# A change to a kernel

A Trainium2 kernel in raw Bass. Each change is traced through the code before it is run; then its result is given, and at the end why.

## The inputs

From the reference program:

~~~python
D_MODEL = 1024
BATCH = 1
SEQ = 512
DEPTH = 2
GRID_W = 64
CTX_LEN = 256
HEAD_DIM = 64
ROPE_THETA = 10000.0
EPS = 1e-6
Q_BLOCK = 128
A_Q_HEADS = 8
A_KV_HEADS = 2
A_WIDTH = A_Q_HEADS * HEAD_DIM
A_KV_WIDTH = A_KV_HEADS * HEAD_DIM
B_WIDTH = D_MODEL // 2
B_WINDOWS = (2, 4, 8, 16)
B_GROUPS = len(B_WINDOWS)
B_GROUP_W = B_WIDTH // B_GROUPS
EVEN_IN = A_WIDTH + 2 * A_KV_WIDTH + B_WIDTH
EVEN_MIX = A_WIDTH + B_WIDTH
C_Q_HEADS = 16
C_KV_HEADS = 4
C_WIDTH = C_Q_HEADS * HEAD_DIM
C_KV_WIDTH = C_KV_HEADS * HEAD_DIM
ODD_IN = C_WIDTH + 2 * C_KV_WIDTH
WINDOW = 128
N_SIDE = WINDOW // Q_BLOCK
BAND_BLOCKS = 2 * N_SIDE + 1
BAND_LEN = BAND_BLOCKS * Q_BLOCK
FFN_HIDDEN = int(math.ceil(8 * D_MODEL / 3 / 256)) * 256
N_EVEN = (DEPTH + 1) // 2
N_ODD = DEPTH // 2
NORM_EPS = 1e-6
A_HEADS = 8
A_NOPE = 64
A_ROPE = 32
A_KV_RANK = 128
A_V_DIM = 64
A_SCALE = (A_NOPE + A_ROPE) ** -0.5
IDX_HEADS = 8
IDX_DIM = 64
TOPK_MAX = 256
B_HEADS = 4
B_QK_DIM = 64
C_HEADS = 16
def setup_inputs(seed=0):
    out = dict(first_inputs(seed))
    for name, value in second_inputs(seed + 1).items():
        if name != "x":
            out[name + "_2"] = value
    return out
def setup_inputs(seed=0):
    import zlib
    import numpy as np
    out = dict(_drawn_inputs(seed))
    spreads = {}
    factors = {'g_pre_mix': 2.685,
     'we_q_gain': 8.0,
     'we_k_gain': 8.0,
     'wo_sink': 64.0,
     'norm_mix_2': 6.447,
     'norm_ffn_2': 6.014,
     'norm_final_2': 8.096,
     'ev_kv_gain_2': 8.0,
     'ev_lambda_2': 7.579,
     'ev_subln_2': 8.0,
     'od_cmp_pe_2': 4.639}
    for name, (base, spread) in spreads.items():
        noise = np.random.default_rng([zlib.crc32(name.encode()), seed]).standard_normal(out[name].shape)
        drawn = base * np.exp(spread * noise) if base else spread * noise
        out[name] = __import__('jax').numpy.asarray(drawn.astype(out[name].dtype))
    for name, factor in factors.items():
        out[name] = (out[name] * factor).astype(out[name].dtype)
    return out
~~~

## The kernel

This version passes the check below. Parts that the changes do not touch are left out, as marked.

~~~python
import math
from contextlib import ExitStack, contextmanager
import numpy as np
import concourse.bass as bass
from concourse import mybir
F32 = mybir.dt.float32
F32R = mybir.dt.float32r
BF16 = mybir.dt.bfloat16
ALU = mybir.AluOpType
ACT = mybir.ActivationFunctionType
AX = mybir.AxisListType
P = 128
D = 1024
DC = D // P
SEQ = 512
CTX = 256
TOK = SEQ + CTX
QT = SEQ // P
HD = 64
# ... lines 20 to 40 left out
    def __init__(self, eng, sem):
        self.eng, self.sem, self.n, self.i, self.per, self.base = eng, sem, 0, None, 0, 0
# ... lines 43 to 48 left out
    def link(self, ins):
        self.eng.wait_ge(self.sem, self.mark(ins))
# ... lines 51 to 63 left out
    def __init__(self, nc, ctx):
        self.nc, self.ctx, self.total = nc, ctx, {}
        self.sems = {}
        self.counted = []
        self.slab_count = 0
        self.side_in = 0
        self.base0 = -(-nc.sbuf_base // 64) * 64
        self.stages = []
        self.row_uses = {}
# ... lines 73 to 77 left out
    def reserve(self, name, n):
        self.sem(name)
        if name not in self.counted:
            self.counted.append(name)
            self.total[name] = 1
        base = self.total[name]
        self.total[name] = base + n
        return base
# ... lines 86 to 90 left out
    def at(self, name, shape, dt, offset):
        return self.nc.alloc_sbuf_tensor_at(name, shape, dt, offset=self.base0 + offset)
# ... lines 93 to 95 left out
    def __init__(self, kit):
        self.kit = kit
        self.prev = self.next = None
        kit.stages.append(self)
# ... lines 100 to 103 left out
    def vector(self, dve, chain):
        pass
    def scalar(self, act, chain):
        pass
    def gpsimd(self, pool, chain):
        pass
class Start(Stage):
    def __init__(self, kit):
        super().__init__(kit)
        kit.reserve("w_lo_ready", 2)
        kit.reserve("slab_mm", 2)
        kit.reserve("psum_free0", 1)
        kit.reserve("psum_free1", 1)
        kit.reserve("o_free", 2)
    def gpsimd(self, pool, chain):
        k = self.kit
        ahead = {"w_lo_ready": 2, "slab_mm": 2, "psum_free0": 1, "psum_free1": 1, "o_free": 2}
        for name in k.counted:
            pool.sem_inc(k.sems[name], 1 + ahead.get(name, 0))
class Pre:
    def __init__(self, kit, cols, shift, groups, hi, lo, twice=False):
        self.kit, self.cols, self.shift, self.groups, self.hi, self.lo, self.twice = kit, cols, shift, groups, hi, lo, twice
        self.T = groups[-1][1]
        self.shift_at = (SEQ, TOK + 2) if twice else (self.T,)
        self.b = {n: kit.reserve(n, c) for n, c in (("pre_hi", DC), ("pre_lo", DC), ("mean_ready", 1), ("r_ready", 1))}
# ... lines 129 to 146 left out
        at = slice(c, c + 1) if isinstance(c, int) else bass.ds(c, 1)
# ... lines 148 to 152 left out
        at = slice(c, c + 1) if isinstance(c, int) else bass.ds(c, 1)
# ... lines 154 to 163 left out
    def __init__(self, kit, w, cols_in, x_in, consts_in, rest_in, masks):
        super().__init__(kit)
        self.w, self.cols_in, self.x_in, self.consts_in, self.rest_in, self.masks = w, cols_in, x_in, consts_in, rest_in, masks
        for name in ("cols_in", "x_in", "consts_in", "rest_in", "silu_0", "silu_c", "mod_mm", "mod_row", "mod_turn", "mod_done", "x_sq", "x_acc"):
            kit.sem(name)
        for c in range(DC):
            kit.sem(f"mod_in{c}")
        self.pre = Pre(kit, kit.scale_mix[:, 0], kit.shift_mix[:, 0], X_CTX, kit.h_hi, kit.h_lo)
# ... lines 172 to 175 left out
        for dst, src in self.cols_in:
            sp.dma_start(dst, src).then_inc(k.sems["cols_in"], 16)
        chunk(0)
        for dst, src in self.x_in:
# ... lines 180 to 182 left out
        for dst, src in self.consts_in:
# ... lines 184 to 187 left out
        for dst, src in self.rest_in:
# ... lines 189 to 195 left out
    def gpsimd(self, pool, chain):
        k = self.kit
        pool.memset(k.silu_c[:], 0.0).then_inc(k.sems["silu_0"], 1)
        self.next.first_low(pool)
# ... lines 200 to 246 left out
        tiles = lambda t: t[:, 0:self.TILES, :].rearrange("p (j b) m -> p j b m", b=4)
# ... lines 248 to 256 left out
    part = ("shift_mix", "scale_mix", "gate_mix", "shift_ffn", "scale_ffn", "gate_ffn").index(name)
    gain = (None, 0, 1, None, 2, 3)[part]
    dst = (k.shift_mix, k.scale_mix, k.gate_mix, k.shift_ffn, k.scale_ffn, k.gate_ffn)[part]
# ... lines 260 to 269 left out
    def __init__(self, kit, w, first, count, per, groups, parts, gated=False):
        self.kit, self.w, self.first, self.per, self.groups, self.parts = kit, w, first, per, groups, parts
# ... lines 272 to 303 left out
        at = slice(self.first, self.first + self.turns * self.per)
# ... lines 305 to 324 left out
    chain.link(act.activation(out, mean, ACT.Ln, bias=k.eps[:, 0:1]))
    return act.activation(out, out, ACT.Exp, scale=-0.5)
class Gate(Stage):
    def __init__(self, kit, groups, cols, norm_cols, shift, hi, lo, twice=False):
        super().__init__(kit)
        self.groups, self.cols, self.T = groups, cols, groups[-1][1]
        kit.stages[-2].feed(self)
        self.b = {n: kit.reserve(n, c) for n, c in (("y_mean", 1), ("y_rstd", 1), ("gate_t", DC), ("gate_x", DC), ("sq_ready", DC), ("sq_used", DC - 1))}
        self.pre = Pre(kit, norm_cols, shift, groups, hi, lo, twice)
# ... lines 334 to 369 left out
    def __init__(self, kit, src, cols, dst):
        super().__init__(kit)
        self.src, self.cols, self.dst, self.T = src, cols, dst, SEQ
        kit.stages[-2].feed(self)
        self.b = {n: kit.reserve(n, 1) for n in ("y_mean", "y_rstd")}
    def scalar(self, act, chain):
        k, r = self.kit, flat(self.kit.ps[:, 6:8])[:, :self.T]
        act.wait_ge(k.sems["y_mean"], self.b["y_mean"] + 1)
        inverse_root(act, chain, k, r, r).then_inc(k.sems["y_rstd"], 1)
    def vector(self, dve, chain):
        k, b, T = self.kit, self.b, self.T
        r = flat(k.ps[:, 6:8])
        dve.wait_ge(k.sems["y_rstd"], b["y_rstd"] + 1)
        for c in range(DC):
            dve.scalar_tensor_tensor(self.dst[:, c], self.src[:, c, 0:T], self.cols[:, 0, c:c + 1], r[:, 0:T], ALU.mult, ALU.mult)
class Linear(Stage):
    def __init__(self, kit, w, hi, lo, groups, mode, dst=None, segs=None, rows=None, norm=None, post=None, tiles=None, close=False, latent=()):
# ... lines 387 to 390 left out
        self.order, self.beside, self.latent, self.to = tiles, None, latent, None
        self.feeds = False
        self.w, self.hi, self.lo, self.mode, self.dst = w, hi, lo, mode, dst
# ... lines 394 to 427 left out
    def feed(self, to=None):
        self.feeds, self.to = True, to
# ... lines 430 to 476 left out
        dst, src = self.tile(m), self.main(s).unsqueeze(1)
# ... lines 478 to 647 left out
    def products(self, pe):
# ... lines 649 to 672 left out
        if isinstance(a, Split):
            def wait(part, c):
                if c in a.chunks and part == 0:
                    pe.wait_ge(k.sems["split_hi"], a.b + a.chunks.index(c) + 1)
                if c in a.chunks and part == 1:
                    pe.wait_ge(k.sems["split_lo"], a.b_lo + a.chunks.index(c) + 1)
# ... lines 679 to 777 left out
class Rope(Stage):
    def __init__(self, kit, t, m0, m1, rot, table, hi=None, lo=None, lo0=0, T=SEQ):
        super().__init__(kit)
        self.t, self.m0, self.n, self.rot, self.table = t, m0, m1 - m0, rot, table
        self.hi, self.lo, self.lo0, self.T = hi, lo, lo0, T
# ... lines 783 to 787 left out
    def turns(self, eng, body, chain=None, per=0):
# ... lines 789 to 795 left out
    def at(self, m, first=None):
        first = self.m0 if first is None else first
        return bass.ds(m + first, 1) if not isinstance(m, int) else slice(first + m, first + m + 1)
# ... lines 799 to 801 left out
    def tensor(self, pe):
        k = self.kit
        def body(m, e):
            self.before(pe, "rot_sum", self.b_a, m, 2)
            pe.matmul(k.ps[:, e % 2, :], self.rot, self.t[:, self.at(m), 0:SEQ], start=True, stop=True).then_inc(k.sems["rot_mm"], 1)
        self.turns(pe, body)
    def gpsimd(self, pool, chain):
        k = self.kit
        def body(m, e):
            self.before(pool, "rot_sum", self.b_a, m, 2)
            pool.tensor_tensor(k.rot_c[:, e % 2, :].unsqueeze(1), self.t[:, self.at(m), 0:SEQ], self.table[:, 0, :].unsqueeze(1), ALU.mult).then_inc(k.sems["rot_cos"], 1)
        self.turns(pool, body)
    def scalar(self, act, chain):
# ... lines 815 to 817 left out
        def body(m, e):
# ... lines 819 to 822 left out
            act.activation(self.hi[:, self.at(m), 0:T], k.rot_q[:, e % 2, 0:T].unsqueeze(1), ACT.Copy).then_inc(k.sems["rot_hi"], 1)
        self.turns(act, body, chain if T > SEQ else None, 1)
    def vector(self, dve, chain):
        k, T = self.kit, self.T
        def low(m, e):
            dve.wait_ge(k.sems["rot_hi"], m + (self.b_h + 1))
            dve.tensor_tensor(self.lo[:, self.at(m, self.lo0), 0:T], k.rot_q[:, e % 2, 0:T].unsqueeze(1), self.hi[:, self.at(m), 0:T].bitcast(F32),
                              ALU.subtract).then_inc(k.sems["rot_done"], 1)
        def body(m, e):
# ... lines 832 to 834 left out
            dve.wait_ge(k.sems["rot_cos"], m + (self.b_c + 1))
            if self.lo is None:
                dve.tensor_tensor(self.t[:, self.at(m), 0:SEQ], k.rot_s[:].unsqueeze(1), k.rot_c[:, e % 2, :].unsqueeze(1), ALU.add).then_inc(k.sems["rot_sum"], 1)
            else:
                self.before(dve, "rot_done", self.b_d, m, 2)
                dve.tensor_tensor(k.rot_q[:, e % 2, 0:SEQ], k.rot_s[:], k.rot_c[:, e % 2, :], ALU.add).then_inc(k.sems["rot_sum"], 1)
# ... lines 841 to 857 left out
class RopeBeside:
    BANKS = (4, 5, 6)
    def __init__(self, kit, linear, rot, table, rot_c, tiles):
        self.kit, self.linear, self.rot, self.table, self.rot_c = kit, linear, rot, table, rot_c
        self.tiles = tiles
        linear.attach(self)
        self.b = {name: kit.reserve(name, len(tiles)) for name in ("rot_mm", "rot_cos", "rot_sum", "rot_done")}
        self.b["rot_hi"] = kit.reserve("rot_hi", sum("lo" in tile for tile in tiles))
    def at(self, s):
        for n, tile in enumerate(self.tiles):
            if tile["slab"] == s:
                return n
        return None
    def count(self, name, n):
        return self.kit.sems[name], self.b[name] + n
    def split_no(self, n):
        return sum("lo" in tile for tile in self.tiles[:n + 1])
    def bank(self, n):
        return self.kit.ps[:, self.BANKS[n % len(self.BANKS)], :]
    def src(self, n):
        return self.linear.tile(self.tiles[n]["slab"])[:, 0, 0:SEQ]
    def is_out(self, eng, s):
        eng.wait_ge(self.kit.sems["tile_out"], self.linear.b_out + s + 1)
    def tensor(self, pe, m):
# ... lines 882 to 885 left out
        if n >= len(self.BANKS):
            pe.wait_ge(*self.count("rot_done", n - len(self.BANKS) + 1))
        pe.matmul(self.bank(n), self.tiles[n].get("rot", self.rot), self.src(n), start=True, stop=True).then_inc(self.kit.sems["rot_mm"], 1)
    def gpsimd(self, pool, m):
        n = self.at(m - 2)
        if n is None:
            return
        self.is_out(pool, m - 2)
        if n >= 2:
            pool.wait_ge(*self.count("rot_sum", n - 1))
        pool.tensor_tensor(self.rot_c[:, n % 2, :], self.src(n), self.tiles[n].get("table", self.table)[:, 0, :], ALU.mult).then_inc(self.kit.sems["rot_cos"], 1)
    def vector(self, dve, chain, m):
        S = self.kit.sems
        n = self.at(m - 2)
        if n is not None:
            tile = self.tiles[n]
            if "lo" in tile:
                dve.wait_ge(*self.count("rot_hi", self.split_no(n)))
                if tile["hi"].shape[-1] > SEQ:
                    dve.tensor_tensor(tile["lo"][:, SEQ:], self.linear.tile(m - 2)[:, 0, SEQ:], tile["hi"][:, SEQ:].bitcast(F32), ALU.subtract)
                dve.tensor_tensor(tile["lo"][:, 0:SEQ], self.bank(n), tile["hi"][:, 0:SEQ].bitcast(F32), ALU.subtract).then_inc(S["rot_done"], 1)
            else:
                dve.wait_ge(*self.count("rot_sum", n + 1))
                dve.sem_inc(S["rot_done"], 1)
        n = self.at(m - 1)
        if n is not None:
            tile = self.tiles[n]
            dve.wait_ge(*self.count("rot_mm", n + 1))
            chain.link(dve.tensor_tensor(self.bank(n), self.bank(n), tile.get("table", self.table)[:, 1, :], ALU.mult))
            dve.wait_ge(*self.count("rot_cos", n + 1))
            dve.tensor_tensor(self.bank(n) if "lo" in tile else self.src(n), self.bank(n), self.rot_c[:, n % 2, :], ALU.add).then_inc(S["rot_sum"], 1)
    def scalar(self, act, chain, m):
        n = self.at(m - 3)
        if n is None or "lo" not in self.tiles[n]:
# ... lines 920 to 922 left out
        if "plain" in tile:
            act.activation(tile["plain"], self.bank(n), ACT.Copy)
        if tile["hi"].shape[-1] > SEQ:
            act.activation(tile["hi"][:, SEQ:], self.linear.tile(m - 3)[:, 0, SEQ:], ACT.Copy)
# ... lines 927 to 935 stand in the diff
        k, v = self.kit, m - 1 - self.first_v
        if v < 0:
            return
        self.is_out(pe, m - 1)
        for n, (j, t0, t1) in enumerate(self.BATCHES):
            if j != v:
                continue
            if n >= 1:
                pe.wait_ge(k.sems["v_tok_in"], self.b_tok + n)
# ... lines 945 to 953 stand in the diff
            if j == v:
                dve.wait_ge(k.sems["v_turned"], self.b_turned + n + 1)
                dve.tensor_copy(self.v_tok[:, t0:t1, j * P:(j + 1) * P], k.ps[:, 7, 0:(t1 - t0) * P].rearrange("p (t c) -> p t c", c=P)).then_inc(k.sems["v_tok_in"], 1)
class CompressBeside(RopeBeside):
    BANKS = (4, 5)
    GATES, MAIN, SMALL = slice(0, 192), slice(192, 320), slice(320, 384)
    SCORES, TURNED, OUT, PAIRS, FIRST = 2, 3, 6, 8, 11
    def __init__(self, kit, linear, rot, table, rot_c, tiles, w1, w1_in, first_v, toks, q0):
# ... lines 962 to 964 left out
        self.w1, self.w1_in, self.first_v, self.toks = w1, w1_in, first_v, toks
# ... lines 966 to 989 left out
        for qi in range(QT):
            ins = pe.transpose(k.ps[0:64, self.TURNED, qi * P:(qi + 1) * P], k.c_s[:, n % 2, qi * 64:qi * 64 + 64], k.ident[:])
        ins.then_inc(k.sems["cs_tr"], 1)
    def cmp_scores(self, pe, n):
        k = self.kit
        pe.wait_ge(*self.count("rot_hi", self.split_no(self.q_tile[n])))
# ... lines 996 to 998 left out
        for qi in range(QT):
# ... lines 1000 to 1008 left out
        part, s = v3(k.c_s[:, n % 2]), v3(k.ps[:, self.SCORES, 0:256])
# ... lines 1010 to 1018 left out
    def cmp_take(self, dve, n):
        k = self.kit
        dve.wait_ge(*self.count2("cs_pv", n + 1))
        dve.tensor_copy(k.o_t[:, n, :], k.ps[:, self.OUT, :]).then_inc(k.sems["cs_out"], 1)
# ... lines 1023 to 1107 left out
    def vector(self, dve, chain, m):
# ... lines 1109 to 1117 left out
        if m in (8, 9):
            kind = m - 8
            dve.wait_ge(*self.count2("comp_mm", kind + 1))
            dve.tensor_copy(k.pe_term[:, kind:kind + 1], self.bank7(slice(500, 501))).then_inc(S["comp_pe"], 1)
# ... lines 1122 to 1141 left out
        if 0 <= v < 4:
            dve.wait_ge(*self.count2("v_turned", v + 1))
            dve.tensor_copy(self.toks[v // 2][:, :, (v % 2) * P:(v % 2 + 1) * P], self.bank7(slice(0, SEQ)).rearrange("p (t c) -> p t c", c=P)).then_inc(S["v_tok_in"], 1)
class ModBeside:
    def __init__(self, kit, linear, w, turns, loads, others=(), last=False):
        self.kit, self.linear, self.w, self.turns, self.loads, self.others, self.last = kit, linear, w, turns, loads, others, last
        self.made = set()
        linear.attach(self)
        for name in ("wide_in0", "wide_in1", "wide_used", "wide_row", "wide_turn"):
            kit.sem(name)
# ... lines 1152 to 1165 left out
    def scalar(self, act, chain, m):
# ... lines 1167 to 1174 left out
        if self.last and m == self.linear.M + 1:
            act.wait_ge(S["wide_used"], DC)
            act.activation(k.wide_sb[:], k.ps[:, 7, :], ACT.Copy).then_inc(S["wide_row"], 1)
    def gpsimd(self, pool, m):
        pass
    def vector(self, dve, chain, m):
        pass
# ... lines 1182 to 1184 left out
        tiles = lambda t: t[:, first:first + 16, :].rearrange("p (j b) m -> p j b m", b=4)
# ... lines 1186 to 1189 left out
class FrontBeside:
    N, VALUES, HALVES = 5, 5, ((0, 0), (1, 1), (0, 1))
    def __init__(self, kit, first, linear, wide, rot, table, hi, lo, v_tok, keys, loads):
        self.kit, self.linear, self.wide, self.rot, self.table, self.hi, self.lo, self.v_tok = kit, linear, wide, rot, table, hi, lo, v_tok
        self.first, self.keys, self.loads = first, keys, loads
        kit.sem("side_in")
        kit.side_in += 16 * len(loads)
        linear.beside = self
# ... lines 1198 to 1200 left out
    def count(self, name, n):
        return self.kit.sems[name], self.b[name] + n
    def rest(self):
        return self.kit.sems["rest_in"], 16 * len(self.first.rest_in)
    def tile(self, n):
        return self.linear.tile(n)[:, 0, :]
    def at(self, n):
        return self.linear.order[n]
# ... lines 1209 to 1212 left out
    def spread(self):
        return flat(self.kit.ps[:, 4:6])[:, :TOK]
    def tensor(self, pe, m):
# ... lines 1216 to 1228 left out
        if 0 <= n < self.N:
            pe.wait_ge(*self.count("head_n", n + 1))
            if n >= 1:
                pe.wait_ge(*self.count("rot_done", n))
            pe.matmul(k.ps[:, 6, :], self.rot, self.tile(n)[:, 0:SEQ], start=True, stop=True).then_inc(S["rot_mm"], 1)
        n = m - 3
        if 0 <= n < self.N:
# ... lines 1236 to 1240 left out
            spread_columns(pe, k, self.spread(), k.hn_rcol[:, self.cols(n)], 2, TOK).then_inc(S["head_spread"], 1)
        if m == 8:
            pe.wait_ge(S["tile_out"], self.linear.b_out + self.VALUES + 1)
# ... lines 1244 to 1247 left out
    def scalar(self, act, chain, m):
# ... lines 1249 to 1255 left out
        if 0 <= m - 8 < 3:
            act.wait_ge(*self.count("rot_done", 1))
# ... lines 1258 to 1260 left out
        if 0 <= n < self.N:
            act.wait_ge(*self.count("rot_sum", n + 1))
            act.activation(self.hi[:, self.at(n), SEQ:TOK], k.head_c[:, n % 2, :], ACT.Copy)
            act.activation(self.hi[:, self.at(n), 0:SEQ], k.ps[:, 6, :], ACT.Copy).then_inc(S["rot_hi"], 1)
        n = m - 3
        if 0 <= n < self.N:
            act.wait_ge(S["tile_out"], self.linear.b_out + n + 1)
# ... lines 1268 to 1273 left out
            act.activation(k.hn_col[:, self.cols(n)], self.sums(), ACT.Sqrt, bias=k.eps[:, 0:1], scale=1.0 / HD).then_inc(S["head_std"], 1)
    def gpsimd(self, pool, m):
# ... lines 1276 to 1278 left out
        if 0 <= n < self.N:
# ... lines 1280 to 1282 left out
            pool.tensor_tensor(k.rot_c0[:, n % 2, :], self.tile(n)[:, 0:SEQ], self.table[:, 0, :], ALU.mult).then_inc(k.sems["rot_cos"], 1)
        if m == 8:
            pool.wait_ge(*self.count("rot_done", 1))
            pool.wait_ge(*self.count("rot_cos", n + 1))
            for part, src in enumerate((self.hi, self.lo)):
                pool.tensor_copy(self.keys[0:64, 1, part, :], src[64:128, self.at(0), :]).then_inc(k.sems["keys_moved"], 1)
# ... lines 1289 to 1319 left out
            dve.tensor_tensor(lo[:, 0:SEQ], k.ps[:, 6, :], hi[:, 0:SEQ], ALU.subtract).then_inc(S["rot_done"], 1)
# ... lines 1321 to 1327 left out
class LatentBeside(RopeBeside):
    BANKS = (6, 7)
    PAIRS, ROUNDS, LATENT, NOPE, VALUES = 4 * QT, TOPK // 8, 6, 8, 22
    def __init__(self, kit, linear, rot, table, rot_c, tiles, loaded, w_uk):
        super().__init__(kit, linear, rot, table, rot_c, tiles)
        self.loaded, self.w_uk = loaded, w_uk
        self.b_uk = kit.dma_count("uk_in", 1)
        self.b2 = {name: kit.reserve(name, n) for name, n in (
            ("iw_turned", 1), ("iw_in", 1), ("idx_mm", self.PAIRS), ("idx_relu", self.PAIRS), ("idx_acc", self.PAIRS),
            ("ckv_sq", 1), ("ckv_mean", 1), ("ckv_r", 1), ("ckv_n", 1), ("ckv_turned", 1), ("ckv_tok", 1),
            ("lat_mm", 4), ("lat_in", 4), ("vb_turned", 4), ("vb_in", 4), ("lam_dots", 1), ("lam_exp", 1))}
# ... lines 1339 to 1342 left out
    def tile(self, m):
        return self.linear.tile(m)[:, 0, :]
# ... lines 1345 to 1424 left out
    def gpsimd(self, pool, m):
        if m == 2:
            pool.wait_ge(self.kit.sems["side_in"], self.loaded)
        super().gpsimd(pool, m)
# ... lines 1429 to 1471 left out
        for qi in range(QT):
# ... lines 1473 to 1481 left out
        for qi in range(1, QT):
            ins = dve.max(k.top8[:, qi, :], k.iscore[:, qi, 0:(qi + 1) * P])
        chain.link(ins)
        for qi in range(1, QT):
# ... lines 1486 to 1489 left out
    def __init__(self, kit, batches):
        super().__init__(kit)
        self.batches = batches
        self.b_t = kit.reserve("tp_ready", len(batches))
        self.b_f = kit.reserve("tp_free", len(batches))
        self.b_h = kit.reserve("tp_hi", sum(1 for b in batches if b[3]))
# ... lines 1496 to 1506 left out
    def scalar(self, act, chain):
        k, h = self.kit, 0
        for n, (_, parts, _, high) in enumerate(self.batches):
            if high:
                act.wait_ge(k.sems["tp_ready"], self.b_t + n + 1)
                high(act, k.ps[0:parts, self.bank(n), :]).then_inc(k.sems["tp_hi"], 1)
# ... lines 1513 to 1521 left out
class Attend(Stage):
    def __init__(self, kit, J, batches, scores, tiles, slots, pv, prepare, marks, finish, pt, spread=False, sink=None, unroll=False, queries=None, meanwhile=None):
        super().__init__(kit)
        self.pt, self.unroll, self.meanwhile = pt, unroll or J <= 2, meanwhile
        self.wide = max(len(tiles(unit[1])) for batch in batches for unit in batch) * P > 512
        self.slots_qk, self.by_qk, self.by_max = (2, 2, 2) if self.wide else (4, 3, 2)
        self.queries = queries
        self.b_q = kit.reserve("q_staged", 4 * J * len(batches) if queries else 0)
        self.J, self.batches, self.scores = J, batches, scores
        self.tiles, self.slots, self.pv, self.prepare, self.marks, self.finish = tiles, slots, pv, prepare, marks, finish
        self.spread, self.sink = spread, sink
# ... lines 1533 to 1542 left out
    def turns(self, eng, body, chain=None, per=0):
# ... lines 1544 to 1554 left out
    def steps(self, eng, unit, batch, chain=None, per=0):
# ... lines 1556 to 1699 left out
    def scalar(self, act, chain):
# ... lines 1701 to 1710 left out
        def unit(j, u, there):
# ... lines 1712 to 1714 left out
            if tr and nt > na:
                s0 = self.slots(n, qi)
                act.wait_ge(S["tr_b"], self.gt(j, u, "tr_b", 1))
                act.activation(self.turned(n, a, s0 + na, s0 + nt, i), k.ps[:, 5, 0:(nt - na) * P].rearrange("p (t c) -> p t c", c=P), ACT.Copy).then_inc(S["pt_b"], 1)
# ... lines 1719 to 1724 left out
        def output(j, n, i):
            if i == self.Z - 1 and self.spread:
                act.wait_ge(S["pv_ready"], self.gb(j, n, "pv_ready", 1))
                act.wait_ge(S["o_free"], self.gb(j, n, "o_free"))
                act.activation(k.spread[:], k.ps[:, 6 + n % 2, 256:512], ACT.Copy).then_inc(S["spread_ready"], 1)
# ... lines 1730 to 1732 left out
class PairAttend(Stage):
    def __init__(self, kit, J, scores, pv, prepare, finish, pt, one=False, spread=False, adds=None):
        super().__init__(kit)
        self.spread = spread
# ... lines 1737 to 1742 left out
    def count(self, name, n):
        return self.kit.sems[name], self.b[name] + n
# ... lines 1745 to 1749 left out
        at = 8 * (p // QT % 2) + 2 * (p % QT)
# ... lines 1751 to 1795 left out
    def vector(self, dve, chain):
# ... lines 1797 to 1800 left out
        def take(b):
            dve.wait_ge(*self.count("spread_ready" if self.spread else "pv_ready", b + 1))
# ... lines 1803 to 1824 left out
    def scalar(self, act, chain):
# ... lines 1826 to 1831 left out
        def spread(b):
# ... lines 1833 to 1835 left out
            act.activation(k.spread[:], self.out(b)[:, 256:512], ACT.Copy).then_inc(S["spread_ready"], 1)
        exp(0)
        for p in range(self.N + 1):
# ... lines 1839 to 1843 left out
            if n >= 0:
                act.wait_ge(*self.count("tr_b", n + 1))
                act.activation(self.turned(n, 0 if self.one else 1), k.ps[:, self.bank(n, 1), 0:(n % QT + 1) * P].rearrange("p (t c) -> p t c", c=P), ACT.Copy).then_inc(S["pt_b"], 1)
        if self.spread:
            spread(self.B - 1)
    def gpsimd(self, pool, chain):
        if not self.adds:
            return
# ... lines 1852 to 1873 stand in the diff
        self.wait = wait
        self.loads = loads
        self.b = kit.side_in
        kit.side_in += 16 * len(loads)
        kit.sem("side_in")
    def scalar(self, act, chain):
        for dst, src in self.loads:
            act.dma_start(dst, src).then_inc(self.kit.sems["side_in"], 16)
        if self.wait:
            act.wait_ge(self.kit.sems["side_in"], self.b + 16 * len(self.loads))
class Scale(Stage):
    def __init__(self, kit, steps):
        super().__init__(kit)
        self.steps = steps
    def vector(self, dve, chain):
        self.steps(dve, chain)
class HeadNorm(Stage):
    def __init__(self, kit, tiles, n, T):
        super().__init__(kit)
        self.tiles, self.n, self.T, self.g = tiles, n, T, P // n
        self.block = kit.block2[:, 0:P:HD] if n == HD else kit.ones[:, 0:1]
        c = len(tiles)
        self.b = {s: kit.reserve(s, m) for s, m in (("hn_sq", c), ("hn_sum", c), ("hn_std", 1), ("hn_rstd", 1), ("hn_spread", c), ("hn_done", c))}
    def col(self, i, q):
        at = (i * (self.T // P) + q) * self.g
# ... lines 1899 to 1908 left out
    def tensor(self, pe):
# ... lines 1910 to 1916 left out
        for i in range(len(self.tiles)):
            if i >= 2:
                pe.wait_ge(S["hn_done"], self.b["hn_done"] + i - 1)
            spread_columns(pe, k, self.spread(i), k.hn_rcol[:, self.col(i, 0).start:self.col(i + 1, 0).start], self.g, T).then_inc(S["hn_spread"], 1)
    def spread(self, i):
        return flat(self.kit.ps[:, 2 + 2 * (i % 2):4 + 2 * (i % 2)])
    def vector(self, dve, chain):
        k, S, T = self.kit, self.kit.sems, self.T
        n = self.col(len(self.tiles), 0).start
        dve.wait_ge(S["hn_std"], self.b["hn_std"] + 1)
        dve.reciprocal(k.hn_rcol[:, 0:n], k.hn_col[:, 0:n]).then_inc(S["hn_rstd"], 1)
        for i, (t, gain) in enumerate(self.tiles):
            dve.wait_ge(S["hn_spread"], self.b["hn_spread"] + i + 1)
            dve.scalar_tensor_tensor(t, t, gain, self.spread(i)[:, :T], ALU.mult, ALU.mult).then_inc(S["hn_done"], 1)
class Products(Stage):
    def __init__(self, kit, jobs):
        super().__init__(kit)
        self.jobs = jobs
        self.b_m = kit.reserve("job_mm", len(jobs))
        self.b_f = kit.reserve("job_free", len(jobs))
        self.b_h = kit.reserve("job_hi", sum(1 for j in jobs if j[2]))
# ... lines 1938 to 1945 left out
    def scalar(self, act, chain):
        k, S = self.kit, self.kit.sems
        for n, (_, out, high) in enumerate(self.jobs):
            if high:
                act.wait_ge(S["job_mm"], self.b_m + n + 1)
                high(act, k.ps[:, 2 * (n % 2):2 * (n % 2) + 2]).then_inc(S["job_hi"], 1)
    def vector(self, dve, chain):
        k, S, h = self.kit, self.kit.sems, 0
        for n, (_, out, high) in enumerate(self.jobs):
            dve.wait_ge(S["job_mm"], self.b_m + n + 1)
            if high:
                h += 1
                dve.wait_ge(S["job_hi"], self.b_h + h)
            out(dve, chain, k.ps[:, 2 * (n % 2):2 * (n % 2) + 2]).then_inc(S["job_free"], 1)
# ... lines 1960 to 1970 left out
        src, step, at = 0, 1, 0
# ... lines 1972 to 1976 left out
        lo = 8 - w // 2
# ... lines 1978 to 1980 left out
class Split(Stage):
    def __init__(self, kit, tiles, in_place=False, chunks=()):
        super().__init__(kit)
        self.chunks = list(chunks)
        self.tiles, self.in_place = tiles, in_place
        self.b = kit.reserve("split_hi", len(tiles))
        self.b_lo = kit.reserve("split_lo", len(tiles))
    def scalar(self, act, chain):
        k, S = self.kit, self.kit.sems
        for n, (src, hi, lo) in enumerate(self.tiles):
# ... lines 1991 to 1997 left out
            act.activation(hi, src, ACT.Copy).then_inc(S["split_hi"], 1)
    def gpsimd(self, pool, chain):
        if self.next:
            self.next.first_low(pool)
    def vector(self, dve, chain):
        k, S = self.kit, self.kit.sems
        for n, (src, hi, lo) in enumerate(self.tiles):
            dve.wait_ge(S["split_hi"], self.b + n + 1)
            dve.tensor_tensor(lo, k.split_t[:, n % 2, :] if self.in_place else src, hi.bitcast(F32), ALU.subtract).then_inc(S["split_lo"], 1)
class Store(Stage):
    def __init__(self, kit, out, src):
        super().__init__(kit)
        self.out, self.src = out, src
        kit.sem("stored")
    def scalar(self, act, chain):
        act.dma_start(self.out, self.src).then_inc(self.kit.sems["stored"], 16)
        act.wait_ge(self.kit.sems["stored"], 16)
class Step(Stage):
    def __init__(self, kit, act_part):
        super().__init__(kit)
        self.act_part = act_part
    def scalar(self, act, chain):
        self.act_part(act, chain)
def memory(kit):
    H, A, Y, TMP, W, C = 24576, 73984, 123136, 147712, 160000, 184576
    k, at = kit, kit.at
# ... lines 2024 to 2039 left out
    k.w_lo = at("w_lo", [P, 2, KMAX * P], F32R, W + 16384)
    k.final = at("final", [P, DC, SEQ], F32, Y)
    k.mod_ring = at("mod_ring", [P, DC, Modulation.TILES * P], F32, H)
    k.x_sq = at("x_sq", [P, 2, TOK], F32, Y)
    k.n_sq = at("n_sq", [P, 2, TOK], F32, A)
    k.n_t = at("n_t", [P, 2, TOK], F32, A + 6144)
    k.qkv, k.qkv_hi = at("qkv", [P, 12, TOK], F32, A), at("qkv_hi", [P, 12, TOK], F32R, A)
    k.qkv2, k.qkv2_hi = at("qkv2", [P, 26, SEQ], F32, A), at("qkv2_hi", [P, 26, SEQ], F32R, A)
# ... lines 2048 to 2054 stand in the diff
    k.parts = at("parts", [P, 2, 256], F32, H + 28672)
    k.spread = at("spread", [P, 256], F32, H + 30720)
    k.part = at("part", [P, 256], F32, H + 31744)
    k.rot_c = at("rot_c", [P, 2, SEQ], F32, W + 8192)
    k.rot_s = at("rot_s", [P, SEQ], F32, W + 12288)
    k.rot_q = at("rot_q", [P, 2, TOK], F32, W + 14336)
    k.split_t = at("split_t", [P, 2, SEQ], F32, H + 8192)
    k.hn_sq = at("hn_sq", [P, 2, TOK], F32, H)
# ... lines 2063 to 2071 left out
    k.lo_1 = at("lo_1", [P, 8, SEQ], F32R, A + 36864)
    k.lo_k1 = at("lo_k1", [P, 2, TOK], F32R, A + 53248)
    k.v_tok = at("v_tok", [P, 6, 256], F32, A + 75776)
# ... lines 2075 to 2083 left out
    k.hi_k1 = at("hi_k1", [P, 2, TOK], F32R, A + 59392)
# ... lines 2085 to 2115 left out
    k.sink, k.neg_sink = small("sink", [P, 16]), small("neg_sink", [P, 16])
    k.kv_gain, k.subln = small("kv_gain", [P, 1]), small("subln", [P, 2])
    k.lam = small("lam", [P, 4, HD])
    k.lam_s = small("lam_s", [P, 8])
    k.nm = small("nm", [P, 4, 1])
    k.rowsum, k.den, k.sink_exp, k.rg = (small(n, [P, 2, 2]) for n in ("rowsum", "den", "sink_exp", "rg"))
    k.rinv = small("rinv", [P, 16])
    k.c_c = at("c_c", [P, D], F32, c[0])
    k.c_s, k.c_pt = at("c_s", [P, 2, 256], F32, c[0]), at("c_pt", [64, SEQ], F32, c[0] + 2048)
    k.chosen = small("chosen", [P, QT, SEQ], BF16)
    k.o_t1, k.o_t = (at(n, [P, 8, SEQ], F32, c[0]) for n in ("o_t1", "o_t"))
    k.w1k, k.w1v = (at(n, [P, CMP_LEN // 2, P], F32, c[0] + o) for n, o in (("w1k", 0), ("w1v", 8192)))
    k.rel = at("rel", [P, 2, 2, SEQ], F32, c[0])
    k.rot_c2 = at("rot_c2", [P, 2, SEQ], F32, c[0] + 8192)
    k.ckv_sq = at("ckv_sq", [P, SEQ], F32, c[0] + 12288)
    k.w_uk = at("w_uk", [P, 4, P], F32, c[0] + 14336)
    k.wide_ring, k.mean = at("wide_ring", [P, 2, 16 * P], F32, c[0]), at("mean", [P, 4, TOK], F32, c[0])
    k.inv_cnt = k.mean
# ... lines 2134 to 2159 left out
def plan(k, d):
    ds = lambda j, at=0, n=1: slice(at + j, at + j + n) if isinstance(j, int) else bass.ds(j + at, n)
    dsx = lambda j, mul, at, n: slice(j * mul + at, j * mul + at + n) if isinstance(j, int) else bass.ds(j * mul + at, n)
# ... lines 2163 to 2182 left out
    def four(n):
        return [(a, 2 * n + i, i, True) for i in range(2) for a in range(2)]
    def queries(hi, lo, tile, lo_tile, col0=0, width=256):
        def of(j, n):
            c = slice(col0 + width * n, col0 + width * n + width)
            return hi[:, ds(j, tile), c], lo[:, ds(j, lo_tile), c]
        return of
# ... lines 2190 to 2196 left out
    def pair_pv(v, terms, pt, units):
# ... lines 2198 to 2206 left out
    def times_spread(dst):
        def finish(dve, chain, o, j, n):
            return dve.tensor_tensor(dst(j, n), o[:, 0:256].unsqueeze(1), k.spread[:].unsqueeze(1), ALU.mult)
        return finish
    unit4 = lambda n, a, i: 4 * n + 2 * i + a
    causal_tiles = lambda qi: list(range(qi + 1))
    causal_terms = lambda n: [(t, t, P if t == 2 * n + 1 else 0, 256) for t in range(2 * n + 2)]
    in_h = lambda c, n: (k.h_hi[:, c, 0:n], k.h_lo[:, c, 0:n])
    in_ha = lambda c: (k.ha[0][:, c, :], k.ha[1][:, c, :])
    no_marks = (lambda u: 0, 0)
# ... lines 2217 to 2228 left out
    Attend(k, 4, [four(0), four(1)],
# ... lines 2230 to 2233 left out
           queries=queries(k.qkv_hi, k.lo_0, 0, 0), meanwhile=window_means(k, k.u_tiles, k.side_in))
    Attend(k, 2, [four(0), four(1)],
# ... lines 2236 to 2239 left out
           queries=lambda j, n: (k.qkv_hi[:, 2 * j + n:2 * j + n + 1, SEQ:TOK], k.lo_0[:, 2 * j + n:2 * j + n + 1, SEQ:TOK]))
# ... lines 2241 to 2248 left out
    Linear(k, d["we_out"], k.h_hi, k.h_lo, X_CTX, "copy", k.y, rows=rows(32, 8, 2, (0, 1), [(0, "scale_ffn", (0, 1))]))
# ... lines 2250 to 2252 left out
                        ("in", 1): (72, 16, 2, (0,), [(1, "shift_ffn", (0,)), (1, "scale_ffn", (0,))]),
                        ("out", 1): (88, 8, 1, (0,), [(1, "gate_ffn", (0,))])})
    g = Gate(k, X_CTX, k.gate_ffn[:, 0], k.scale_mix[:, 1], k.shift_mix[:, 1], k.h_hi, k.h_lo, twice=True)
# ... lines 2256 to 2270 stand in the diff
            if regions and i != 4 and tiles[i - 1] + 1 == t:
                regions[-1][2] += P
            else:
                regions.append([i * P, t * P, P])
            if t < 4 and t == qi - 1:
                masks.append((i * P, k.band_l))
# ... lines 2277 to 2290 stand in the diff
    Linear(k, d["wo_out"], k.h_hi, k.h_lo, X_ONLY, "copy", k.y)
    g = Gate(k, X_ONLY, k.gate_mix[:, 1], k.scale_ffn[:, 1], k.shift_ffn[:, 1, 0:1], k.h_hi, k.h_lo)
    ffn(1, X_ONLY, (k.h_hi, k.h_lo), g.pre)
    g = Gate(k, X_ONLY, k.gate_ffn[:, 1], k.gains2[:, 0], None, *k.ha)
    ev_in = Linear(k, d["ev_in"], *k.ha, X_ONLY, "copy", k.qkv2,
                   [(0, 1, HD ** -0.5), (1, 2, 8 ** -0.5), (2, 7, 1.0), (7, 8, A_SCALE), (8, 18, 1.0), (18, 22, HD ** -0.5), (22, 26, 1.0)], norm=g.pre, tiles=EV_TILES, close=True)
    small_rope = {"rot": k.rot_a[:], "table": k.table[:, 1]}
    LatentBeside(k, ev_in, k.rot_b[:], k.table[:, 0], k.rot_c2,
                 [{"slab": s} for s in (0, 2, 3, 4, 5)] + [{"slab": s, **small_rope} for s in (7, 12, 13)]
                 + [{"slab": 14 + m, "hi": k.qkv2_hi[:, 14 + m, :], "lo": k.lo_2[:, m, :]} for m in range(8)], latent_in, d["w_uk"])
# ... lines 2301 to 2363 left out
    def scores3(pe, s, turn, qi):
        kind, grp, j = turns3[turn]
        hi, lo = keys_at[2 * kind + grp]
        return paired_scores(pe, s, qi, k.q_hi[:, 4 * grp + j, :], k.lo_3[:, 4 * grp + j, :], k.qkv2_hi[:, hi, :], k.lo_3[:, lo, :])
    def gated(dve, chain, rinv, probs, turn, qi):
        kind, grp, j = turns3[turn]
        first = (8 * grp + j) * 3 + kind + 1
        return dve.tensor_tensor(rinv, rinv, k.gates[:, qi, first:first + 13:12], ALU.mult)
    def pv3(pe, o, b):
        kind, grp, j = turns3[b // 2]
        n, v_tok = b % 2, (k.vs_tok, k.vw_tok)[kind]
# ... lines 2375 to 2383 left out
    def add_part(pool, b):
        kind, grp, j = turns3[b // 2]
# ... lines 2386 to 2460 left out
def tables():
    f = np.float32
    t = np.arange(SEQ)
    def table(pos_of, freqs, group):
# ... lines 2465 to 2473 left out
    def rot(group):
# ... lines 2475 to 2569 left out
~~~

## The check

Each version is built for the chip and then run in the instruction-level simulator with its race detector on. The run must end, and the outputs must be finite and agree with the reference within bounds. A version can fail by a data race, a semaphore race, a deadlock, NaN or inf, wrong values, a read of memory that it has not written, or a refusal by the build. The simulator fills memory that was never written with NaN and refuses most reads of bytes that still belong to an earlier tile.

## Change 1, to the kernel above

~~~diff
--- before.py
+++ after.py
@@ -927,9 +927,12 @@
         act.activation(tile["hi"][:, 0:SEQ], self.bank(n), ACT.Copy).then_inc(self.kit.sems["rot_hi"], 1)
 class WindowBeside(RopeBeside):
     BATCHES = [(0, 0, 4), (0, 4, 6), (1, 0, 4), (1, 4, 6)]
-    def __init__(self, kit, linear, rot, table, rot_c, tiles, first_v, v_tok):
+    COPIES = [(g, a, b) for g in range(2) for a, b in ((0, 0), (1, 1), (0, 1))]
+    AT = 6
+    def __init__(self, kit, linear, rot, table, rot_c, tiles, first_v, v_tok, keys):
         super().__init__(kit, linear, rot, table, rot_c, tiles)
-        self.first_v, self.v_tok = first_v, v_tok
+        self.first_v, self.v_tok, self.keys = first_v, v_tok, keys
+        self.b_keys = kit.reserve("keys_moved", 4)
         self.b_turned, self.b_tok = kit.reserve("v_turned", 4), kit.reserve("v_tok_in", 4)
     def tensor(self, pe, m):
         super().tensor(pe, m)
@@ -945,9 +948,30 @@
             for t in range(t0, t1):
                 ins = pe.transpose(k.ps[:, 7, (t - t0) * P:(t - t0 + 1) * P], self.linear.tile(m - 1)[:, 0, t * P:(t + 1) * P], k.ident[:])
             ins.then_inc(k.sems["v_turned"], 1)
+    def copy(self, m):
+        return self.COPIES[m - self.AT] if 0 <= m - self.AT < len(self.COPIES) else None
+    def scalar(self, act, chain, m):
+        super().scalar(act, chain, m)
+        if self.copy(m):
+            g, a, b = self.copy(m)
+            act.wait_ge(*self.count("rot_hi", 2))
+            act.activation(self.keys[g][64 * b:64 * b + 64, a, 0, :], self.tiles[g]["hi"][64 * a:64 * a + 64, :].bitcast(F32), ACT.Copy)
+    def gpsimd(self, pool, m):
+        super().gpsimd(pool, m)
+        k = self.kit
+        if 0 <= m - self.AT < 4:
+            g, part = (m - self.AT) // 2, (m - self.AT) % 2
+            pool.wait_ge(*self.count("rot_done", 2))
+            pool.wait_ge(*self.count("rot_cos", self.at(m - 2) + 1))
+            pool.tensor_copy(self.keys[g][0:64, 1, part, :], self.tiles[g][("hi", "lo")[part]][64:128, :]).then_inc(k.sems["keys_moved"], 1)
+            pool.wait_ge(k.sems["keys_moved"], self.b_keys + m - self.AT + 1)
     def vector(self, dve, chain, m):
         super().vector(dve, chain, m)
         k, v = self.kit, m - 1 - self.first_v
+        if self.copy(m):
+            g, a, b = self.copy(m)
+            dve.wait_ge(*self.count("rot_done", 2))
+            dve.tensor_copy(self.keys[g][64 * b:64 * b + 64, a, 1, :], self.tiles[g]["lo"][64 * a:64 * a + 64, :])
         if m == 0:
             dve.tensor_scalar(k.neg_sink[:], k.sink[:], -1.0, None, ALU.mult)
         for n, (j, t0, t1) in enumerate(self.BATCHES):
@@ -1852,22 +1876,6 @@
         for b in range(self.B):
             pool.wait_ge(*self.count("part_ready", b + 1))
             self.adds(pool, b).then_inc(self.kit.sems["part_used"], 1)
-class PadKeys(Stage):
-    def __init__(self, kit, jobs):
-        super().__init__(kit)
-        self.jobs = jobs
-    def scalar(self, act, chain):
-        for dst, hi, lo in self.jobs:
-            for a, b in ((0, 0), (1, 1), (0, 1)):
-                act.activation(dst[64 * b:64 * b + 64, a, 0, :], hi[64 * a:64 * a + 64], ACT.Copy)
-    def vector(self, dve, chain):
-        for dst, hi, lo in self.jobs:
-            for a, b in ((0, 0), (1, 1), (0, 1)):
-                dve.tensor_copy(dst[64 * b:64 * b + 64, a, 1, :], lo[64 * a:64 * a + 64])
-    def gpsimd(self, pool, chain):
-        for dst, hi, lo in self.jobs:
-            for part, src in enumerate((hi, lo)):
-                pool.tensor_copy(dst[0:64, 1, part, :], src[64:128])
 class Load(Stage):
     def __init__(self, kit, loads, wait=True):
         super().__init__(kit)
@@ -2048,7 +2056,7 @@
     k.probs = at("probs", [P, 2, TOK], F32, H)
     k.pt6 = at("pt6", [P, 2, 2, 6, 256], F32, H + 6144)
     k.pt4 = at("pt4", [P, 2, 2, 4, 256], F32, H + 6144)
-    k.keys = [at(f"keys{n}", [P, 2, 2, TOK], F32R, o) for n, o in enumerate((H + 34816, W + 8192))]
+    k.keys = [at(f"keys{n}", [P, 2, 2, TOK], F32R, o) for n, o in enumerate((Y, Y + 12288))]
     k.probs2 = at("probs2", [P, 3, 2, SEQ], F32, H)
     k.pt_pair = at("pt_pair", [P, 2, 2, 4, 256], F32, H + 12288)
     k.pt_one = at("pt_one", [P, 2, 1, 4, 256], F32, H + 12288)
@@ -2256,15 +2264,11 @@
     wo_in = Linear(k, d["wo_in"], k.h_hi, k.h_lo, X_CTX, "copy", k.qkv, [(0, 2, HD ** -0.5), (2, 12, 1.0)], norm=g.pre, tiles=WO_TILES, latent=range(2, 10))
     WindowBeside(k, wo_in, k.rot_a[:], k.table[:, 0], k.rot_c1,
                  [{"slab": m, "hi": k.hi_k1[:, m, :], "lo": k.lo_k1[:, m, :]} for m in range(2)]
-                 + [{"slab": 2 + m, "hi": k.qkv_hi[:, m, 0:SEQ], "lo": k.lo_1[:, m, :]} for m in range(8)], 10, k.v_tok)
+                 + [{"slab": 2 + m, "hi": k.qkv_hi[:, m, 0:SEQ], "lo": k.lo_1[:, m, :]} for m in range(8)], 10, k.v_tok, k.keys)
     near = lambda qi: list(range(max(0, qi - 1), min(QT - 1, qi + 1) + 1))
     window_tiles = lambda qi: [4, 5] + near(qi) if qi < 2 else near(qi) + [4, 5]
     window_terms = lambda n: ([(0, 4, 0, 256), (1, 5, 0, 256), (2, 0, 0, 256), (3, 1, 0, 256), (4, 2, P, 256)] if n == 0 else
                               [(1, 2, 0, 256), (2, 3, 0, 256), (3, 4, 0, 256), (4, 5, 0, 256), (0, 1, 0, P)])
-    PadKeys(k, [(k.keys[0], k.hi_k1[:, 0, :], k.lo_k1[:, 0, :])])
-    def second_keys(pool, chain, j, n):
-        a, b = j // 2, j % 2
-        chain.link(pool.tensor_copy(k.keys[1][64 * b:64 * b + 64, a, n, :], (k.hi_k1, k.lo_k1)[n][64 * a:64 * a + 64, 1, :]))
     def scores_window(pe, s, j, a, qi, grp):
         tiles, regions, masks = window_tiles(qi), [], []
         for i, t in enumerate(tiles):
@@ -2277,14 +2281,14 @@
             if t < 4 and t == qi + 1:
                 masks.append((i * P, k.band_r))
         return stacked_scores(pe, s, a, qi * P, k.keys[grp][:, a], regions, masks)
-    for grp in range(2):
-        def sinks(j, a, grp=grp):
-            at = dsx(j, 1, 8 * grp + 4 * a, 1)
-            return k.neg_sink[:, at], k.sink[:, at]
-        Attend(k, 4, [four(0), four(1)], lambda pe, s, j, a, qi, grp=grp: scores_window(pe, s, j, a, qi, grp), window_tiles, lambda n, qi: int(qi == 3),
-               pair_pv(lambda a, t, grp=grp: k.v_tok[:, t, (2 * grp + a) * HD:(2 * grp + a + 1) * HD], window_terms, k.pt6, unit4),
-               None, no_marks, times_spread(lambda j, n, grp=grp: k.o_t1[:, ds(j, 4 * grp), 256 * n:256 * n + 256]), k.pt6, spread=True, sink=sinks,
-               queries=queries(k.qkv_hi, k.lo_1, 4 * grp, 4 * grp), meanwhile=second_keys if grp == 0 else None)
+    def sinks(j, a):
+        at = slice(8 * (j // 4) + 4 * a + j % 4, 8 * (j // 4) + 4 * a + j % 4 + 1)
+        return k.neg_sink[:, at], k.sink[:, at]
+    def pv_window(pe, o, j, n):
+        return pair_pv(lambda a, t: k.v_tok[:, t, (2 * (j // 4) + a) * HD:(2 * (j // 4) + a + 1) * HD], window_terms, k.pt6, unit4)(pe, o, j, n)
+    Attend(k, 8, [four(0), four(1)], lambda pe, s, j, a, qi: scores_window(pe, s, j, a, qi, j // 4), window_tiles, lambda n, qi: int(qi == 3),
+           pv_window, None, no_marks, times_spread(lambda j, n: k.o_t1[:, ds(j), 256 * n:256 * n + 256]), k.pt6, spread=True, sink=sinks,
+           unroll=True, queries=queries(k.qkv_hi, k.lo_1, 0, 0))
     Load(k, [(k.table[:, 0], d["table64"]), (k.table[:, 1], d["table32"])], wait=False)
     latent_in = k.side_in
     Split(k, [(k.o_t1[:, m, :], *in_h(m, SEQ)) for m in range(8)], chunks=range(8))
~~~

### Trace

1. The diff, hunk by hunk.
   - `WindowBeside` gains `keys`, `COPIES` and `AT = 6`, and reserves 4 counts of `keys_moved`.
   - It gains Act copies (hi), DVE copies (lo) and Pool copies (the 64:128 to 0:64 moves) at m = 6..11, with Pool at m = 6..9.
   - `PadKeys` is removed.
   - `k.keys` moves from `H + 34816`, `W + 8192` to `Y`, `Y + 12288`.
   - The call passes `k.keys`. `PadKeys(...)` and `second_keys` go.
   - Two `Attend(k, 4, ...)` become one `Attend(k, 8, ..., unroll=True)`, with `sinks`, `pv_window` and queries indexed by j = 0..7.

2. Counts. `reserve` returns a base that starts at 1, and `Start` increments each counted semaphore by 1 plus its ahead value. `count("rot_hi", 2)` is therefore met after two increments. Tiles n = 0, 1 are slabs 0, 1. Act's rope turn is n = at(m-3), so the second rot_hi comes at m = 4. DVE makes rot_done 2 at m = 3. Is there a cycle at m = 6? Act and DVE wait on work they issued earlier. Pool waits on DVE m = 3, which needs Act m = 4, and neither printed chain needs Pool past m = 6. `keys_moved` takes b_keys+1..b_keys+4, each increment waited for at once by Pool. No deadlock shows.

3. Coverage of the keys. The copies (0,0), (1,1), (0,1) fill [0:64, a=0], [64:128, a=1] and [64:128, a=0]. Pool fills [0:64, a=1] for parts 0 and 1. Both groups and both parts are complete as regions, and the shapes are [64, 768] on each side. Operands are SBUF only, so the bar on PSUM operands does not touch Pool here.

4. The merged Attend. For j = 0, 3, 4, 7: queries take tiles 0, 3, 4, 7, and the old form used 4*grp + j, which is the same. Sinks at j = 5, a = 1 give 8 + 4 + 1 = 13, as before with grp 1, j 1. The output `ds(j)` matches `ds(j, 4 * grp)`. The integer j that `j // 4` needs rests on `unroll=True`; the body of `turns` and the inner signature of `pair_pv` are left out. Nothing printed contradicts them.

5. The new place of the keys, in bytes. `H, A, Y, TMP, W, C = 24576, 73984, 123136, 147712, 160000, 184576`, so Y - A = 49152. One key buffer is 2*2*768*4 = 12288 bytes: keys[0] is Y..Y+12288 and keys[1] is Y+12288..Y+24576, exactly up to TMP. Which live buffers spill past A's end? Among them are:
   - `k.lo_1` at A+36864, 16384 bytes: ends at A+53248 = Y+4096. Tiles 6 and 7 are Y..Y+4096.
   - `k.lo_k1` at A+53248: Y+4096..Y+10240. Tile 0 is Y+4096..7168, tile 1 is Y+7168..10240.
   - `k.hi_k1` at A+59392: Y+10240..Y+16384. Tile 0 is Y+10240..13312, tile 1 is Y+13312..16384.
   
   The sources of the copies lie inside the destinations. The old places H+34816 and W+8192 did not touch these ranges.

6. The quarters of keys[0], 3072 bytes each: (a0, hi) Y+0, (a0, lo) Y+3072, (a1, hi) Y+6144, (a1, lo) Y+9216. Do the engines reach shared bytes unordered? First pair: Pool m = 6 writes [0:64] at Y+6144..9216, and DVE m = 6 reads `lo_k1[0][0:64]` at Y+4096..7168. Before its copy, DVE's super call at m = 6 handles n = 5 and waits `rot_cos` 6. Pool issues that at m = 7, behind its wait on `keys_moved` for m = 6. This pair is ordered, with the write first, so DVE then copies hi values from Y+6144..7168 as if they were lo. The values are already wrong.

7. Second pair: Act m = 7, copy (1,1), writes [64:128] at Y+6144..9216; DVE m = 7 reads lo_k1[0][64:128] at Y+4096..7168. DVE m = 7 handles n = 5 first and waits `rot_hi` 6, made by Act at m = 8 behind the copy. The Trainium skill states ScalarE's queue is strict FIFO. Ordered again, and wrong again.

8. Third pair: Pool m = 7, g = 0, part 1, reads `lo_k1[0][64:128]`, Y+4096..7168, while Act m = 7 writes partitions 64:128 at Y+6144..9216. They share Y+6144..7168. Pool's printed waits there are tile_out for slab 5, rot_sum 4, rot_done 2 and rot_cos 6. Act's are rot_sum for n = 4 and rot_hi 2. rot_sum 5 needs rot_cos 5, which is Pool m = 6, before the copy in question. No printed wait makes Act m = 7 follow Pool's m = 7 copy, and none makes Pool m = 7 follow Act m = 7. The pair is unordered.

9. Fourth pair: Pool m = 7 writes [0:64] at Y+9216..12288; Act m = 8, copy (0,1), reads `hi_k1[0][0:64]` at Y+10240..13312. Act m = 8 handles n = 5 and needs rot_sum 6, which needs rot_cos 6. Pool issues that before its m = 7 copy, and the copy's own `keys_moved` increment is waited for by Pool alone. Unordered again. The remaining waits of `Linear` are left out, so this rests on the printed ones.

10. Other damage, in order on its own queue. DVE m = 6 copies source Y+4096..7168 to destination Y+3072..6144 on the same partitions. The Trainium skill's VectorE page warns that an overlapping single-source copy in a 2-port mode is wrong near the halves. At m = 10 and m = 11 DVE writes lo_1 tiles 6 and 7 over Y..Y+4096, destroying the hi key copied at m = 6..8. The values would be wrong on every schedule.

11. Weighing. The counts, coverage and merged indices hold. The move to Y lays the keys over lo_1, lo_k1 and hi_k1 while these are live. The result would be wrong numbers, but the Act and Pool accesses in steps 8 and 9 meet the race detector during wo_in, before any output is compared. A data race is the forecast, with wrong values as the runner-up.

Verdict before the run: it fails with a data race (chance of passing: 3 in 100).

### Result

The version read memory that it had not written, or went out of bounds.

~~~text
RuntimeError: Attempt to read data for sbuf tensor lo_k1_102 (id: 59) accessed memory that's potentially conflicting with
  - keys0_80 (line 92, 
~~~

## Trying a fix

Step 5 found this fault: `lo_k1`, named in the message, lies at Y+4096..Y+10240, inside `keys0` at Y..Y+12288. Step 6 gives the likely first read, DVE's at m = 6; the message is cut after `line 92`. The repair needs disjoint live bytes, ordered in-place folding included.

~~~diff
--- before.py
+++ after.py
@@ -928,5 +928,5 @@
 class WindowBeside(RopeBeside):
     BATCHES = [(0, 0, 4), (0, 4, 6), (1, 0, 4), (1, 4, 6)]
-    COPIES = [(g, a, b) for g in range(2) for a, b in ((0, 0), (1, 1), (0, 1))]
+    COPIES = {6: (0, 1), 7: (1, 1), 10: (0, 0), 11: (1, 0)}
     AT = 6
     def __init__(self, kit, linear, rot, table, rot_c, tiles, first_v, v_tok, keys):
@@ -950,11 +950,13 @@
             ins.then_inc(k.sems["v_turned"], 1)
     def copy(self, m):
-        return self.COPIES[m - self.AT] if 0 <= m - self.AT < len(self.COPIES) else None
+        return self.COPIES.get(m)
     def scalar(self, act, chain, m):
         super().scalar(act, chain, m)
         if self.copy(m):
-            g, a, b = self.copy(m)
-            act.wait_ge(*self.count("rot_hi", 2))
-            act.activation(self.keys[g][64 * b:64 * b + 64, a, 0, :], self.tiles[g]["hi"][64 * a:64 * a + 64, :].bitcast(F32), ACT.Copy)
+            g, a = self.copy(m)
+            act.wait_ge(*self.count("rot_done", 2))
+            if a == 0:
+                act.wait_ge(self.kit.sems["keys_moved"], self.b_keys + 2 * g + 2)
+            chain.link(act.activation(self.keys[g][a][64:128, 0, :], self.tiles[g]["hi"][64 * a:64 * a + 64, :].bitcast(F32), ACT.Copy))
     def gpsimd(self, pool, m):
         super().gpsimd(pool, m)
@@ -964,5 +966,5 @@
             pool.wait_ge(*self.count("rot_done", 2))
             pool.wait_ge(*self.count("rot_cos", self.at(m - 2) + 1))
-            pool.tensor_copy(self.keys[g][0:64, 1, part, :], self.tiles[g][("hi", "lo")[part]][64:128, :]).then_inc(k.sems["keys_moved"], 1)
+            pool.tensor_copy(self.keys[g][1][0:64, part, :], self.tiles[g][("hi", "lo")[part]][64:128, :]).then_inc(k.sems["keys_moved"], 1)
             pool.wait_ge(k.sems["keys_moved"], self.b_keys + m - self.AT + 1)
     def vector(self, dve, chain, m):
@@ -970,7 +972,9 @@
         k, v = self.kit, m - 1 - self.first_v
         if self.copy(m):
-            g, a, b = self.copy(m)
+            g, a = self.copy(m)
             dve.wait_ge(*self.count("rot_done", 2))
-            dve.tensor_copy(self.keys[g][64 * b:64 * b + 64, a, 1, :], self.tiles[g]["lo"][64 * a:64 * a + 64, :])
+            if a == 0:
+                dve.wait_ge(k.sems["keys_moved"], self.b_keys + 2 * g + 2)
+            chain.link(dve.tensor_copy(self.keys[g][a][64:128, 1, :], self.tiles[g]["lo"][64 * a:64 * a + 64, :]))
         if m == 0:
             dve.tensor_scalar(k.neg_sink[:], k.sink[:], -1.0, None, ALU.mult)
@@ -2057,5 +2061,4 @@
     k.pt6 = at("pt6", [P, 2, 2, 6, 256], F32, H + 6144)
     k.pt4 = at("pt4", [P, 2, 2, 4, 256], F32, H + 6144)
-    k.keys = [at(f"keys{n}", [P, 2, 2, TOK], F32R, o) for n, o in enumerate((Y, Y + 12288))]
     k.probs2 = at("probs2", [P, 3, 2, SEQ], F32, H)
     k.pt_pair = at("pt_pair", [P, 2, 2, 4, 256], F32, H + 12288)
@@ -2136,4 +2139,6 @@
     k.rel = at("rel", [P, 2, 2, SEQ], F32, c[0])
     k.rot_c2 = at("rot_c2", [P, 2, SEQ], F32, c[0] + 8192)
+    k.keys = [[at(f"keys{g}{a}", [P, 2, TOK], F32R, o) for a, o in enumerate(pair)]
+              for g, pair in enumerate(((A + 53248, c[0] + 10240), (A + 59392, A + 24576)))]
     k.ckv_sq = at("ckv_sq", [P, SEQ], F32, c[0] + 12288)
     k.w_uk = at("w_uk", [P, 4, P], F32, c[0] + 14336)
@@ -2264,5 +2269,5 @@
     wo_in = Linear(k, d["wo_in"], k.h_hi, k.h_lo, X_CTX, "copy", k.qkv, [(0, 2, HD ** -0.5), (2, 12, 1.0)], norm=g.pre, tiles=WO_TILES, latent=range(2, 10))
     WindowBeside(k, wo_in, k.rot_a[:], k.table[:, 0], k.rot_c1,
-                 [{"slab": m, "hi": k.hi_k1[:, m, :], "lo": k.lo_k1[:, m, :]} for m in range(2)]
+                 [{"slab": m, "hi": k.keys[m][0][:, 0, :], "lo": k.keys[m][0][:, 1, :]} for m in range(2)]
                  + [{"slab": 2 + m, "hi": k.qkv_hi[:, m, 0:SEQ], "lo": k.lo_1[:, m, :]} for m in range(8)], 10, k.v_tok, k.keys)
     near = lambda qi: list(range(max(0, qi - 1), min(QT - 1, qi + 1) + 1))
@@ -2281,5 +2286,5 @@
             if t < 4 and t == qi + 1:
                 masks.append((i * P, k.band_r))
-        return stacked_scores(pe, s, a, qi * P, k.keys[grp][:, a], regions, masks)
+        return stacked_scores(pe, s, a, qi * P, k.keys[grp][a][:], regions, masks)
     def sinks(j, a):
         at = slice(8 * (j // 4) + 4 * a + j % 4, 8 * (j // 4) + 4 * a + j % 4 + 1)
~~~

Each group's first unit receives the rope output itself and is folded only after its upper half has been copied out. The second units use o_t1 tiles 5 to 7, written after group 0 is finished, and qkv tiles 8 and 9, likely the raw keys, dead after rot_done 2. That tile order, an idle c[0] region during wo_in and a usable Act chain rest on left-out lines; the merged Attend is also untested. A pass is somewhat likelier than not. Chance of passing: 60 in 100.

The patched version passed the check.

The run confirms that the addresses, the folding and the merged `Attend` hold together in the check; the patched version was not run on a chip. It cures the fault: each first unit is now the rope's own output. All copies stay beside `wo_in`; given up are the keys' place at `Y`, the (0, 0) copies and the turn of group 0's fold, which moves from m = 8 to m = 10. Group 1's fold stays at m = 11. The tile order, `c[0]` and the Act chain were guesses at left-out lines. No run tested the `chain.link` calls alone.

## Why change 1 failed

The rule that decides is the check's: it "refuses most reads of bytes that still belong to an earlier tile", here a read through one tensor's name after a write through another's. Before the change the keys lay at `H + 34816` and `W + 8192`, clear of their sources. A chip would be harmed: by the printed waits, DVE copies hi values into the lo key.

The trace in hindsight. Step 11 went wrong: "the Act and Pool accesses in steps 8 and 9 meet the race detector during wo_in". Step 6 had already reached the likely pair and found it ordered, "with the write first", then closed it with "The values are already wrong". It was not tested against the check's own sentence on reads of an earlier tile's bytes. By the printed waits that refusal holds on every schedule, and the ordered pair of step 7 is a second read of the same kind. Whether it or a race report on the pairs of steps 8 and 9 comes first cannot be read from the code; the run reported the refused read.

The overlap arithmetic in step 5 recounts correctly. By the printed waits the pairs of steps 8 and 9 are unordered, but waits of `Linear` are left out, and no run showed whether the race detector would report them. In the patched version the rope writes hi and lo through the keys' own tensors, and the fold over each upper half waits for Pool's `keys_moved` and for the copying engine's own `chain.link`. The faults of steps 7 to 10 go too.

To carry over. When a buffer moves onto the address of tensors that are still to be read, work out both byte ranges and look for a write through the new name that is ordered before a read of the same bytes through the old one, with no write through the old name between them. Under this checker such an ordered pair is, for most reads, a refused read on every schedule, so ordering the pair does not by itself make it safe, and the refusal must be weighed beside a race on any unordered pair.
